# A change to a kernel

A Trainium2 kernel in Tile for eight cores. Each change is traced through the code before it is run; then its result is given, and at the end why.

## The inputs

From the reference program:

~~~python
D_MODEL = 1024
BATCH = 1
SEQ = 1024
DEPTH = 1
CONV_CH = D_MODEL // 2
CONV_K = 3
N_HEADS = 8
HEAD_DIM = (D_MODEL // 2) // N_HEADS
N_KV_HEADS = 2
GQA = N_HEADS // N_KV_HEADS
N_BRANCH = 3
CMP_BLOCK = 32
CMP_STRIDE = 16
CMP_HIDDEN = 256
SEL_BLOCK = 64
SEL_TOP = 16
WINDOW = 512
Q_BLOCK = 128
D_FF = ((8 * D_MODEL // 3 + 255) // 256) * 256
NORM_EPS = 1e-6
kernel_name = "hymba_conv_nsa_alibi_block"
_drawn_inputs = setup_float32
def setup_float32(seed: int = 0) -> dict:
    key = jax.random.key(0)
    ks = jax.random.split(key, 20)
    nrm = jax.random.normal
    d_in = sum(_proj_sizes())
    f = jnp.float32
    return {
        "x": nrm(ks[0], (BATCH, SEQ, D_MODEL), f),
        "norm1_g": 1.0 + 0.1 * nrm(ks[1], (DEPTH, D_MODEL), f),
        "w_in": nrm(ks[2], (DEPTH, D_MODEL, d_in), f) * D_MODEL ** -0.5,
        "conv_w": nrm(ks[3], (DEPTH, CONV_K, CONV_CH), f) * CONV_K ** -0.5,
        "k_cmp_pos": 0.1 * nrm(ks[4], (DEPTH, CMP_BLOCK, HEAD_DIM), f),
        "k_cmp_w1": nrm(ks[5], (DEPTH, CMP_BLOCK * HEAD_DIM, CMP_HIDDEN), f) * (CMP_BLOCK * HEAD_DIM) ** -0.5,
        "k_cmp_w2": nrm(ks[6], (DEPTH, CMP_HIDDEN, HEAD_DIM), f) * CMP_HIDDEN ** -0.5,
        "v_cmp_pos": 0.1 * nrm(ks[7], (DEPTH, CMP_BLOCK, HEAD_DIM), f),
        "v_cmp_w1": nrm(ks[8], (DEPTH, CMP_BLOCK * HEAD_DIM, CMP_HIDDEN), f) * (CMP_BLOCK * HEAD_DIM) ** -0.5,
        "v_cmp_w2": nrm(ks[9], (DEPTH, CMP_HIDDEN, HEAD_DIM), f) * CMP_HIDDEN ** -0.5,
        "gn_conv_g": 1.0 + 0.1 * nrm(ks[10], (DEPTH, CONV_CH), f),
        "gn_nsa_g": 1.0 + 0.1 * nrm(ks[11], (DEPTH, N_HEADS * HEAD_DIM), f),
        "w_out": nrm(ks[12], (DEPTH, CONV_CH + N_HEADS * HEAD_DIM, D_MODEL), f) * (CONV_CH + N_HEADS * HEAD_DIM) ** -0.5,
        "norm2_g": 1.0 + 0.1 * nrm(ks[13], (DEPTH, D_MODEL), f),
        "w_gate": nrm(ks[14], (DEPTH, D_MODEL, D_FF), f) * D_MODEL ** -0.5,
        "w_up": nrm(ks[15], (DEPTH, D_MODEL, D_FF), f) * D_MODEL ** -0.5,
        "w_down": nrm(ks[16], (DEPTH, D_FF, D_MODEL), f) * D_FF ** -0.5,
        "norm_f_g": 1.0 + 0.1 * nrm(ks[17], (D_MODEL,), f),
    }
def setup_float32(seed=0):
    import zlib
    import numpy as np
    out = dict(_drawn_inputs(seed))
    spreads = {}
    factors = {'k_cmp_pos': 8.0}
    for name, (base, spread) in spreads.items():
        noise = np.random.default_rng([zlib.crc32(name.encode()), seed]).standard_normal(out[name].shape)
        drawn = base * np.exp(spread * noise) if base else spread * noise
        out[name] = __import__('jax').numpy.asarray(drawn.astype(out[name].dtype))
    for name, factor in factors.items():
        out[name] = (out[name] * factor).astype(out[name].dtype)
    return out
def setup_inputs():
    return {k: jnp.asarray(v).astype(jnp.bfloat16) for k, v in setup_float32(0).items()}
~~~

## The kernel

This version passes the check below. Parts that the changes do not touch are left out, as marked.

~~~python
import numpy as np
import ml_dtypes
import concourse.bass as bass
from concourse import mybir
from concourse.libnrt import PhysicalAddress
from concourse.masks import make_identity
from concourse.replica_groups import get_dma_mask_from_physical, logical_to_physical_core_id
AF = mybir.ActivationFunctionType
ALU = mybir.AluOpType
AX = mybir.AxisListType
BF = mybir.dt.bfloat16
F32 = mybir.dt.float32
GROUPS = [list(range(8))]
# ... lines 14 to 31 left out
    to = logical_to_physical_core_id(base + arm.logical % 8, arm.node_id_4)
    return sum(bin(get_dma_mask_from_physical(logical_to_physical_core_id(base + r, arm.node_id_4), to)).count("1")
               for r in senders)
def _tables():
# ... lines 36 to 38 left out
    for h in range(8):
        s = 2.0 ** -(h + 1)
        qc[h] = np.stack([np.full(1024, s), np.full(1024, s), -s * 32.0 * (j // 32), -s * (j % 32)])
    ce = 16 * np.arange(63) + 31
    kcc = np.stack([np.ones(63), 32.0 * (ce // 32), ce % 32, np.ones(63), np.ones(63)])
    a = np.arange(128)
    mu = np.where(a[None, :] > a[:, None], NEG, 0.0)
    mw = np.where(a[None, :] <= a[:, None], NEG, 0.0)
    t = np.arange(1024)
    mc = np.where(ce[None, :] > t[:, None], NEG, 0.0)
    mcq = mc.reshape(8, 128, 63).transpose(1, 0, 2).reshape(128, 504)
    masks = np.concatenate([mu, mu.T, mw, mw.T, mcq], axis=1)
    hm = np.ones((8, 2))
    hm[0] = 0.0
    c = lambda v: np.ascontiguousarray(v).astype(ml_dtypes.bfloat16)
    return c(kc), c(qc), c(kcc), c(masks), c(mc.T), np.ascontiguousarray(hm).astype(np.float32)
def kernel(tc, ins, outs):
    nc = tc.nc
    out = outs[0]
    kc_np, qc_np, kcc_np, masks_np, mct_np, hm_np = _tables()
    t_kc = nc.inline_tensor(kc_np, name="t_kc")
    t_qc = nc.inline_tensor(qc_np, name="t_qc")
    t_kcc = nc.inline_tensor(kcc_np, name="t_kcc")
# ... lines 62 to 67 stand in the diff
    w_up = ins["w_up"][0].rearrange("(k p) c -> p k c", p=128)
    w_down = ins["w_down"][0].rearrange("(k p) c -> p k c", p=128)
    with tc.sbuf_pool(name="sb", bufs=1) as sb, tc.sbuf_pool(name="wk", bufs=2) as wk, \
            tc.psum_pool(name="pp", bufs=2) as pp:
        def ps_a(name, dt=F32, shape=None):
            return pp.tile(shape or [128, 512], dt, name=name, tag="pa", bufs=3)
        def ps_b(name, dt=F32, shape=None):
            return pp.tile(shape or [128, 512], dt, name=name, tag="pb", bufs=2)
        def ps_o(name, dt=F32, shape=None):
            return pp.tile(shape or [128, 512], dt, name=name, tag="po", bufs=1)
        def sml(name, dt=F32, shape=None):
            return pp.tile(shape or [128, 512], dt, name=name, tag="sml", bufs=1)
        def mid(name, dt=F32, shape=None):
            return pp.tile(shape or [128, 512], dt, name=name, tag="mid", bufs=1)
# ... lines 82 to 85 left out
        def hold(ins_, on, cls=DC.Sync):
            tc.add_manual_dep(ins_.ins, on.ins.name, mybir.DependencyInfo(cls, DR.DATA), reason="load order")
        def ld(dst, src, on=None):
            d = nc.sync.dma_start(out=dst, in_=src)
            if on is not None:
                hold(d, on)
            return d
# ... lines 93 to 95 left out
        warm = sb.tile([128, 512], BF, name="warm")
        nc.vector.memset(warm[:], 0.0)
# ... lines 98 to 100 left out
        nc.vector.memset(ones[:], 1.0)
        x_sb = sb.tile([128, 1024], BF, name="x_sb", tag="t8")
        ld(x_sb[:], ins["x"][0, bass.ds(pid * 128, 128), :])
        wkv = sb.tile([128, 8, 792], BF, name="wkv", tag="B")
        wq = wslot("wq", "A")
        for half in range(2):
            ld(wkv[:, half * 4:half * 4 + 4], w_in[:, half * 4:half * 4 + 4, 2048:2840])
        vec2 = sb.tile([44, 128], BF, name="vec2")
        ld(vec2[0:12, :], ins["conv_w"].rearrange("o k (r f) -> (o k r) f", f=128))
# ... lines 110 to 117 stand in the diff
        kas = {b: sb.tile([128, 1024], BF, name="ka" + b) for b in "sw"}
        kac = sb.tile([128, 63], BF, name="kac")
        for one in (*kas.values(), *qas.values(), kac):
            nc.vector.memset(one[64:128, :], 0.0)
        for b in "swc":
            ld(qas[b][65:69, :], t_qc[bass.ds(pid, 1)].rearrange("o r t -> (o r) t"))
        for b in "sw":
            ld(kas[b][64:69, :], t_kc[:, :])
        ld(kac[64:69, :], t_kcc[:, :])
        xh = sb.tile([2, 1024], BF, name="xh", tag="t2")
        hoff = nc.sync.snap((pid * 128 + 1022) % 1024)
        ld(xh[:], ins["x"][0, bass.ds(hoff, 2), :])
        hm = sb.tile([2, 1], F32, name="hm")
        ld(hm[:], t_hm[bass.ds(pid, 1), :].rearrange("o t -> t o"))
        vecs = sb.tile([24, 128], BF, name="vecs")
        nc.scalar.dma_start(out=vecs[0:8, :], in_=ins["norm1_g"].rearrange("o (r f) -> (o r) f", f=128))
        nc.scalar.dma_start(out=vecs[8:16, :], in_=ins["norm2_g"].rearrange("o (r f) -> (o r) f", f=128))
        nc.scalar.dma_start(out=vecs[16:20, :], in_=ins["gn_conv_g"].rearrange("o (r f) -> (o r) f", f=128))
        nc.scalar.dma_start(out=vecs[20:24, :], in_=ins["gn_nsa_g"].rearrange("o (r f) -> (o r) f", f=128))
        wact = sb.tile([128, 1], F32, name="wact")
        nc.scalar.activation(wact[:], warm[:, 0:1], AF.Exp)
        idt = sb.tile([128, 128], BF, name="idt")
        make_identity(nc, idt[:])
# ... lines 141 to 143 left out
        nc.gpsimd.memset(vac[:, 64:65], 1.0)
        w2 = {kind: sb.tile([32, 8, 64], BF, name="w2" + kind) for kind in ("k", "v")}
        masks = sb.tile([128, 1016], BF, name="masks")
        mU, mUT, mW, mWT = (masks[:, i * 128:(i + 1) * 128] for i in range(4))
        mC = masks[:, 512:1016]
        mCT = sb.tile([63, 1024], BF, name="mCT")
        def rstd(ss, n, width, name):
            ms = sb.tile([n, 1], F32, name=name + "_ms")
            nc.gpsimd.tensor_scalar(ms[:], ss, 1.0 / width, EPS, op0=ALU.mult, op1=ALU.add)
# ... lines 153 to 161 stand in the diff
        r1 = rstd(ss1[:], 128, 1024, "n1")
        u = sb.tile([128, 1024], BF, name="u", tag="t3")
        nc.vector.tensor_scalar(u[:], x_sb[:], r1[:], None, op0=ALU.mult)
        pv = sml("pv", BF, [128, 24])
        nc.tensor.transpose(pv[:], vecs[:], idt[0:24, 0:24])
        vT = sb.tile([128, 24], F32, name="vT")
        nc.vector.tensor_copy(vT[:], pv[:])
        g1T, g2T, gcT, gnT = vT[:, 0:8], vT[:, 8:16], vT[:, 16:20], vT[:, 20:24]
        uT = sb.tile([128, 8, 130], BF, name="uT")
        ptrs = [ps_a("ptr", BF, [128, 4, 128]) for _ in range(2)]
        for k in range(8):
            nc.tensor.transpose(ptrs[k // 4][:, k % 4], u[:, k * 128:(k + 1) * 128], idt[:])
        nc.vector.tensor_tensor(uT[:, 0:4, 2:130], ptrs[0][:], g1T[:, 0:4].unsqueeze(2).to_broadcast([128, 4, 128]), op=ALU.mult)
        for k in range(4, 8):
            nc.scalar.activation(uT[:, k, 2:130], ptrs[1][:, k - 4], AF.Copy, scale=g1T[:, k:k + 1])
# ... lines 177 to 181 left out
        for a in (2, 3, 0, 1):
            pk = ps_a("pk", F32, [128, 128])
# ... lines 184 to 197 left out
        with tc.collective(replica_groups=GROUPS, shared_outs=[ckr[:]], sems=1, stream="c") as cc:
            (s0,) = cc.sems
            cc.remote_dma_broadcast_einops(ckr[:], cx[:].rearrange("p a t -> p (a t)"), remote_sem=s0, repeat="R p f -> S p R f")
            cc.wait_inc(s0, 16, acquire=[ckr[:]])
# ... lines 202 to 219 left out
        for e in range(2):
            qxe = nc.scalar.activation(qx[:, 4 + e:8:2], pqs[1][e * 64:e * 64 + 64], AF.Copy, scale=0.125)
        vr = sb.tile([128, 8, 134], BF, name="vr")
        rt = lambda ap: ap.rearrange("p (r t) -> p r t", t=128)
        with tc.collective(replica_groups=GROUPS, shared_outs=[vr[:], qas["w"][:], kas["s"][:], kas["w"][:]], sems=4, stream="a") as cc:
            s0, s1, s2, s3 = cc.sems
            P2P = "R p S f -> S p R f"
            cc.remote_dma_broadcast_einops(rt(kas["s"][0:64, :]), kx[:, :, 0], remote_sem=s0, rearrange=P2P)
            cc.remote_dma_broadcast_einops(rt(kas["w"][0:64, :]), kx[:, :, 1], remote_sem=s1, rearrange=P2P)
            cc.remote_dma_broadcast_einops(vr[:], vx[:], remote_sem=s2, rearrange=P2P)
            cc.remote_dma_broadcast_einops(rt(qas["w"][0:64, :]), qx[:], remote_sem=s3, rearrange=P2P)
            cc.wait_inc(s0, 16, acquire=[kas["s"][:]])
            cc.wait_inc(s1, 16, acquire=[kas["w"][:]])
            cc.wait_inc(s2, 16, acquire=[vr[:]])
            xw = cc.wait_inc(s3, 16, acquire=[qas["w"][:]])
        pv2 = sml("pv2", BF, [128, 44])
        nc.tensor.transpose(pv2[:], vec2[:], idt[0:44, 0:44])
        cwT = sb.tile([128, 12], F32, name="cwT")
        nc.vector.tensor_copy(cwT[:], pv2[:, 0:12])
        posT = sb.tile([128, 32], BF, name="posT")
        nc.vector.tensor_copy(posT[:], pv2[:, 12:44])
        for a in range(4):
# ... lines 242 to 262 stand in the diff
        def gelu():
            nc.vector.tensor_tensor(h2[:], hv[:], hv[:], op=ALU.mult)
            nc.vector.tensor_scalar(h3[:], h2[:], 0.044715, 1.0, op0=ALU.mult, op1=ALU.add)
            nc.vector.tensor_tensor(h2[:], h3[:], hv[:], op=ALU.mult)
            nc.scalar.activation(h3[:], h2[:], AF.Tanh, scale=GC)
# ... lines 268 to 278 stand in the diff
            rh = rstd(ssh[:], 2, 1024, "nh")
            rhm = sb.tile([2, 1], F32, name="rhm")
            nc.vector.tensor_tensor(rhm[:], rh[:], hm[:], op=ALU.mult)
            uh = sb.tile([2, 1024], BF, name="uh", tag="t1")
            nc.vector.tensor_scalar(uh[:], xh[:], rhm[:], None, op0=ALU.mult)
            return uh
        def halo2(uh):
            pth = sml("pth", BF, [128, 8, 2])
            for k in range(8):
                nc.tensor.transpose(pth[:, k], uh[:, k * 128:(k + 1) * 128], idt[0:2, 0:2])
            nc.vector.tensor_tensor(uT[:, :, 0:2], pth[:], g1T.unsqueeze(2).to_broadcast([128, 8, 2]), op=ALU.mult)
        def cmp_kv():
            pkc = sml("pkc", F32, [64, 63])
            for r in range(8):
                nc.tensor.matmul(pkc[:], w2["k"][:, r], hr[:, r, 0:63], start=r == 0, stop=r == 7)
            last = nc.vector.tensor_scalar(kac[0:64, :], pkc[:], 0.5, None, op0=ALU.mult)
            pvc = sml("pvc", F32, [63, 64])
            for r in range(8):
                nc.tensor.matmul(pvc[:], hr[:, r, 63:126], w2["v"][:, r], start=r == 0, stop=r == 7)
            nc.vector.tensor_scalar(vac[:, 0:64], pvc[:], 0.5, None, op0=ALU.mult)
            return last
        o_x = sb.tile([128, 2, 8, 64], BF, name="o_x", tag="t6")
        o_acc = sb.tile([128, 8, 64], F32, name="o_acc", tag="t2")
        gcol = {"s": 131, "w": 132, "c": 130}
        vcol = {"s": 0, "w": 65}
        def add_group(i0, b, po, mode):
            isl = slice(i0, i0 + 4)
            pos = wk.tile([128, 4, 65], F32, name="pos", bufs=2)
            nc.scalar.copy(pos[:], po[:])
            rec = wk.tile([128, 4], F32, name="rec", bufs=4)
            if b == "c":
                nc.vector.tensor_scalar(rec[:], pos[:, :, 64], 1e-30, None, op0=ALU.max)
                nc.vector.reciprocal(rec[:], rec[:])
            else:
                nc.vector.reciprocal(rec[:], pos[:, :, 64])
            cf = wk.tile([128, 4], F32, name="cf", bufs=4)
            nc.vector.tensor_tensor(cf[:], rec[:], vr[:, isl, gcol[b]], op=ALU.mult)
            cfb = cf[:].unsqueeze(2).to_broadcast([128, 4, 64])
            if mode == "first":
                nc.gpsimd.tensor_tensor(o_acc[:, isl], pos[:, :, 0:64], cfb, op=ALU.mult)
            elif mode == "mid":
                tmp = wk.tile([128, 4, 64], F32, name="tmp", bufs=2)
                nc.gpsimd.tensor_tensor(tmp[:], pos[:, :, 0:64], cfb, op=ALU.mult)
                nc.gpsimd.tensor_tensor(o_acc[:, isl], tmp[:], o_acc[:, isl], op=ALU.add)
            else:
                tmp = wk.tile([128, 4, 64], F32, name="tmp", bufs=2)
# ... lines 325 to 335 stand in the diff
            js = keys(b, i)
            n = len(js) * 128
            nch = (n + 511) // 512
            nm = wk.tile([128, 1], BF, name="nm", bufs=6)
            part = wk.tile([128, 2], F32, name="part", bufs=4) if nch > 1 else None
            for c in range(nch):
                c0, cw = c * 512, min(512, n - c * 512)
                k0 = js[0] * 128 + c0
                ps = ps_a("ps")
                extra = []
                if c == nch - 1:
                    extra.append((cw - 128, mU))
                if c == 0 and b == "w" and i >= 4:
                    extra.append((0, mW))
                for ei, (eo, em) in enumerate(extra):
# ... lines 351 to 362 stand in the diff
            nc.scalar.copy(qas[b][64:65, i * 128:(i + 1) * 128], pr[64:65, :])
        def stage_b(b, i):
            qt = qas[b][:, i * 128:(i + 1) * 128]
            js = keys(b, i)
            pe = wk.tile([128, 1024], BF, name="pe", tag="b2", bufs=6)
            probs[b, i] = pe
            for c in range(0, len(js), 4):
                jc = js[c:c + 4]
                pt = ps_b("pt")
                for jj, j in enumerate(jc):
                    em = mUT if j == i else (mWT if (b == "w" and j == i - 4) else None)
                    dst = pt[:, jj * 128:(jj + 1) * 128]
                    nc.tensor.matmul(dst, kas[b][:, j * 128:(j + 1) * 128], qt, start=True, stop=em is None)
                    if em is not None:
                        nc.tensor.matmul(dst, idt[:], em, start=False, stop=True)
                nc.scalar.activation(pe[:, c * 128:(c + len(jc)) * 128], pt[:, 0:len(jc) * 128], AF.Exp)
        def stage_c(b, i, po):
            js = keys(b, i)
            pe = probs[b, i]
            for jj, j in enumerate(js):
# ... lines 383 to 397 stand in the diff
        def conv_mm(c, bi):
            if bi == 0:
                conv_ps[c] = mid("pc", F32, [128, 390])
            nm_ = ("cc", "ch", "cb")[bi]
            for k in range(8):
                nc.tensor.matmul(conv_ps[c][:, bi * 130:bi * 130 + 130], wc[nm_][:, k, c * 128:(c + 1) * 128], uT[:, k, :], start=k == 0, stop=k == 7)
        def conv_ew(c):
            pc = conv_ps[c]
            ccs = wk.tile([128, 390], F32, name="ccs", tag="b2", bufs=6)
            nc.scalar.copy(ccs[:], pc[:])
            nc.vector.tensor_tensor(ccs[:, 130:260], ccs[:, 0:130], ccs[:, 130:260], op=ALU.mult)
            uu = ccs[:, 130:260]
            t0 = wk.tile([128, 3, 128], F32, name="t0", tag="b2", bufs=6)
            nc.vector.tensor_scalar(t0[:, 0], uu[:, 0:128], cwT[:, c:c + 1], None, op0=ALU.mult)
            for q in (1, 2):
                nc.vector.scalar_tensor_tensor(t0[:, q], uu[:, q:q + 128], cwT[:, 4 * q + c:4 * q + c + 1], t0[:, q - 1], op0=ALU.mult, op1=ALU.add)
            y = ccs[:, 0:128]
            nc.vector.tensor_tensor(y, t0[:, 2], ccs[:, 262:390], op=ALU.mult)
            nc.gpsimd.tensor_tensor(ysq[:, c], y, y, op=ALU.mult)
            nc.gpsimd.tensor_scalar(yg[:, c], y, gcT[:, c:c + 1], None, op0=ALU.mult)
        co = sb.tile([128, 1024], BF, name="co", tag="t1")
        rcs = []
        def conv_stat():
            pss = sml("pss", F32, [128, 1])
            for c in range(4):
                nc.tensor.matmul(pss[:], ysq[:, c], ones[:], start=c == 0, stop=c == 3)
            ssc = sb.tile([128, 1], F32, name="ssc")
            nc.vector.tensor_copy(ssc[:], pss[:])
            rcs.append(rstd(ssc[:], 128, 512, "nc"))
        def conv_out(d):
            pco = mid("pco")
            for c in range(4):
                nc.tensor.matmul(pco[:], yg[:, c], woc[:, c, d * 512:(d + 1) * 512], start=c == 0, stop=c == 3)
            nc.scalar.activation(co[:, d * 512:(d + 1) * 512], pco[:], AF.Copy, scale=rcs[0][:])
# ... lines 432 to 441 left out
        def cmp_max(hf):
            pr = sml("prc", F32, [65, 512])
            for i in range(4):
                nc.tensor.matmul(pr[64:65, i * 128:(i + 1) * 128], nmc[:, hf * 4 + i:hf * 4 + i + 1], idt[:], start=True, stop=True)
            nc.scalar.copy(qas["c"][64:65, hf * 512:hf * 512 + 512], pr[64:65, :])
        def cmp_b(hf):
            sl = slice(hf * 512, hf * 512 + 512)
            ptc = ps_b("ptc", F32, [63, 512])
            nc.tensor.matmul(ptc[:], kac[:], qas["c"][:, sl], start=True, stop=False, skip_group_check=True)
            nc.tensor.matmul(ptc[:], idt[0:63, 0:63], mCT[:, sl], start=False, stop=True, skip_group_check=True)
            nc.scalar.activation(pec[:, sl], ptc[:], AF.Exp)
        def cmp_c(hf, mode):
            po = ps_o("poc", F32, [128, 4, 65])
            for i in range(4):
                nc.tensor.matmul(po[:, i], pec[:, (hf * 4 + i) * 128:(hf * 4 + i + 1) * 128], vac[:], start=True, stop=True)
            add_group(hf * 4, "c", po, mode)
        units = [("w", i) for i in (7, 6, 5, 4)] + [("s", i) for i in (3, 2, 1, 0)] + \
                [("w", i) for i in (3, 2, 1, 0)] + [("s", i) for i in (4, 5, 6, 7)]
        pos_ = {}
        def do_c(n):
            b, i = units[n]
            if n % 4 == 0:
# ... lines 464 to 477 stand in the diff
            if n + 1 < 16:
                put_max(*units[n + 1])
            if n == 14:
# ... lines 481 to 490 stand in the diff
                ld(x2[:], ins["x"][0, bass.ds((pid // 2) * 256, 256), :].rearrange("(s p) d -> p s d", p=128))
                wgt = sb.tile([128, 8, 1408], BF, name="wgt")
                wut = sb.tile([128, 8, 1408], BF, name="wut")
                wds = [sb.tile([128, 4, 1024], BF, name="wd0", tag="A"), sb.tile([128, 4, 1024], BF, name="wd1", tag="B")]
                gf = sb.tile([128, 1024], BF, name="gf", tag="t3")
                for wt, wsrc in ((wgt, w_gate), (wut, w_up)):
                    ld(wt[:, :, 0:512], wsrc[:, :, 0:512])
            if n == 9:
# ... lines 499 to 512 stand in the diff
            if n == 13:
# ... lines 514 to 537 stand in the diff
        ov = o_r[:].rearrange("p s r f -> p s (r f)")
# ... lines 539 to 568 stand in the diff
                pu2 = ps_a("pu2", BF, [128, 4, 128])
                for k in range(4):
                    nc.tensor.transpose(pu2[:, k], u2[:, (hf * 4 + k) * 128:(hf * 4 + k + 1) * 128], idt[:])
                ks = slice(hf * 4, hf * 4 + 4)
                if hf:
                    nc.vector.tensor_tensor(u2T[:, ks, t * 128:(t + 1) * 128], pu2[:], g2T[:, ks].unsqueeze(2).to_broadcast([128, 4, 128]), op=ALU.mult)
                else:
                    for k in range(4):
                        nc.scalar.activation(u2T[:, k, t * 128:(t + 1) * 128], pu2[:, k], AF.Copy, scale=g2T[:, k:k + 1])
        act = sb.tile([128, 11, 256], BF, name="act")
        CH = ((0, 4), (4, 4), (8, 3))
        def gate_up(t, q):
            f0, nf = CH[q]
            tk = slice(t * 128, t * 128 + 128)
            cw = nf * 128
            pg = ps_a("pg")
            pu = ps_b("pu")
            for dst, wt in ((pg, wgt), (pu, wut)):
                for f in range(nf):
                    for k in range(8):
                        nc.tensor.matmul(dst[:, f * 128:(f + 1) * 128], wt[:, k, (f0 + f) * 128:(f0 + f + 1) * 128], u2T[:, k, tk], start=k == 0, stop=k == 7)
            th = wk.tile([128, 512], F32, name="th", tag="b2", bufs=6)
            nc.scalar.activation(th[:, 0:cw], pg[:, 0:cw], AF.Tanh, scale=0.5)
            sl_ = wk.tile([128, 512], F32, name="sl_", tag="b2", bufs=6)
            nc.vector.scalar_tensor_tensor(sl_[:, 0:cw], th[:, 0:cw], 1.0, pg[:, 0:cw], op0=ALU.add, op1=ALU.mult)
# ... lines 594 to 629 stand in the diff
                for arm in tc.SwitchCoreId([E.Pool], n=256):
                    r = arm.logical % 8
                    if r % 2 == t:
                        cc.remote_dma(allo[:, r // 2], fin[:], remote_sem=s0, **_to(arm, 0))
                    else:
                        cc.wait_entry_barrier(synchronizes=[allo[:]])
# ... lines 636 to 656 stand in the diff
        gate_up(1, 1)
        finish(0, mg)
        gate_up(1, 2)
        mg = down(1)
        finish(1, mg)
        order.__exit__(None, None, None)
~~~

## The check

Each version is built for the chip and then run in the instruction-level simulator with its race detector on. The run must end, and the outputs must be finite and agree with the reference within bounds. A version can fail by a data race, a semaphore race, a deadlock, NaN or inf, wrong values, a read of memory that it has not written, or a refusal by the build. The simulator fills memory that was never written with NaN and refuses most reads of bytes that still belong to an earlier tile. Tile gives a tile its slot at its first write; tiles of one tag take their slots in the order in which the code first writes them, while other ready work may be reordered; a deadlock over slots is found when the kernel is built.

## Change 1, to the kernel above

~~~diff
--- before.py
+++ after.py
@@ -62,6 +62,7 @@
     t_masks = nc.inline_tensor(masks_np, name="t_masks")
     t_mct = nc.inline_tensor(mct_np, name="t_mct")
     t_hm = nc.inline_tensor(hm_np, name="t_hm")
+    t_zero = nc.inline_tensor(np.zeros((1, 4096), ml_dtypes.bfloat16), name="t_zero")
     w_in = ins["w_in"][0].rearrange("(k p) c -> p k c", p=128)
     w_out = ins["w_out"][0].rearrange("(k p) c -> p k c", p=128)
     w_gate = ins["w_gate"][0].rearrange("(k p) c -> p k c", p=128)
@@ -110,8 +111,6 @@
         ld(vec2[12:28, :], ins["k_cmp_pos"].rearrange("o (r a) d -> (o r) (a d)", a=2))
         ld(vec2[28:44, :], ins["v_cmp_pos"].rearrange("o (r a) d -> (o r) (a d)", a=2))
         w1 = {kind: sb.tile([128, 16, 32], BF, name="w1" + kind) for kind in ("k", "v")}
-        for kind in ("k", "v"):
-            ld(w1[kind][:], ins[kind + "_cmp_w1"][0].rearrange("(j p) c -> p j c", p=128))
         for half in range(2):
             ld(wq[:, half * 4:half * 4 + 4], w_in[:, half * 4:half * 4 + 4, 1536:2048])
         qas = {b: sb.tile([128, 1024], BF, name="qa" + b) for b in "swc"}
@@ -153,9 +152,11 @@
             r = sb.tile([n, 1], F32, name=name + "_r")
             nc.gpsimd.tensor_tensor(r[:], ms[:], half_c[0:n], op=ALU.pow)
             return r
-        wps = mid("wps")
-        for _ in range(30):
-            nc.tensor.matmul(wps[:, 0:256], warm[:, 0:128], warm[:, 0:256], start=True, stop=True)
+        def keep_warm(n, w=256):
+            wps = mid("wps")
+            for _ in range(n):
+                nc.tensor.matmul(wps[:, 0:w], warm[:, 0:128], warm[:, 0:w], start=True, stop=True)
+        keep_warm(30)
         junk = sb.tile([128, 1024], BF, name="junk")
         ss1 = sb.tile([128, 1], F32, name="ss1")
         nc.scalar.activation(junk[:], x_sb[:], AF.Square, accum_out=ss1[:])
@@ -242,21 +243,21 @@
             nc.vector.tensor_copy(ck[:, a], ckr[:, :, a * 64:a * 64 + 64])
         ckf = ck[:].rearrange("p a r t -> p a (r t)")
         cb = sb.tile([32, 2], F32, name="cb")
-        pb = ps_a("pb", F32, [32, 2])
-        for ki, kind in enumerate(("k", "v")):
-            for j in range(16):
-                nc.tensor.matmul(pb[:, ki:ki + 1], w1[kind][:, j], posT[:, ki * 16 + j:ki * 16 + j + 1], start=j == 0, stop=j == 15)
-        nc.vector.tensor_copy(cb[:], pb[:])
-        ph = ps_a("ph", F32, [32, 4, 63])
-        for ki, kind in enumerate(("k", "v")):
-            for j in range(16):
-                nc.tensor.matmul(ph[:, ki * 2:ki * 2 + 2], w1[kind][:, j], ckf[:, ki * 2:ki * 2 + 2, j:j + 497:8], start=j == 0, stop=j == 15)
         gt = [sb.tile([32, 4, 63], F32, name=f"gt{q}") for q in range(3)]
         hv, h2, h3 = gt
-        for ki in range(2):
-            nc.scalar.activation(hv[:, ki * 2:ki * 2 + 2], ph[:, ki * 2:ki * 2 + 2], AF.Identity, bias=cb[:, ki:ki + 1])
-        nc.gpsimd.tensor_copy(qas["s"][0:64, :], qas["w"][0:64, :])
-        nc.gpsimd.tensor_copy(qas["c"][0:64, :], qas["w"][0:64, :])
+        def bias_mm():
+            pb = sml("pb", F32, [32, 2])
+            for ki, kind in enumerate(("k", "v")):
+                for j in range(16):
+                    nc.tensor.matmul(pb[:, ki:ki + 1], w1[kind][:, j], posT[:, ki * 16 + j:ki * 16 + j + 1], start=j == 0, stop=j == 15)
+            nc.vector.tensor_copy(cb[:], pb[:])
+        def hidden_mm():
+            ph = mid("ph", F32, [32, 4, 63])
+            for ki, kind in enumerate(("k", "v")):
+                for j in range(16):
+                    nc.tensor.matmul(ph[:, ki * 2:ki * 2 + 2], w1[kind][:, j], ckf[:, ki * 2:ki * 2 + 2, j:j + 497:8], start=j == 0, stop=j == 15)
+            for ki in range(2):
+                nc.scalar.activation(hv[:, ki * 2:ki * 2 + 2], ph[:, ki * 2:ki * 2 + 2], AF.Identity, bias=cb[:, ki:ki + 1])
         hsb = sb.tile([32, 2, 2, 63], BF, name="hsb")
         hx = sb.tile([32, 8, 2, 63], BF, name="hx")
         hr = sb.tile([32, 8, 126], BF, name="hr")
@@ -268,11 +269,12 @@
         def gelu2():
             nc.vector.scalar_tensor_tensor(hsb[:].rearrange("p k h n -> p (k h) n"), h3[:], 1.0, hv[:], op0=ALU.add, op1=ALU.mult)
             for h in range(2):
-                nc.vector.tensor_copy(hx[:, 4 * h:4 * h + 4], hsb[:, :, h].unsqueeze(1).to_broadcast([32, 4, 2, 63]))
+                hxe = nc.vector.tensor_copy(hx[:, 4 * h:4 * h + 4], hsb[:, :, h].unsqueeze(1).to_broadcast([32, 4, 2, 63]))
             with tc.collective(replica_groups=GROUPS, shared_outs=[hr[:]], sems=1, stream="c") as cc:
                 (s0,) = cc.sems
                 cc.remote_dma_broadcast_einops(hr[:], hx[:].rearrange("p s k n -> p s (k n)"), remote_sem=s0, rearrange="R p S f -> S p R f")
                 cc.wait_inc(s0, 16, acquire=[hr[:]])
+            return hxe
         def halo():
             ssh = sb.tile([2, 1], F32, name="ssh")
             nc.scalar.activation(junk[0:2], xh[:], AF.Square, accum_out=ssh[:])
@@ -325,11 +327,13 @@
                 nc.vector.tensor_tensor(tmp[:], pos[:, :, 0:64], cfb, op=ALU.mult)
                 for t in range(2):
                     two = lambda ap: ap.unsqueeze(2).to_broadcast([128, 2, 2, 64])
-                    nc.vector.tensor_tensor(o_x[:, t, i0:i0 + 4].rearrange("p (a e) f -> p a e f", e=2),
-                                            two(tmp[:, t::2]), two(o_acc[:, i0 + t:i0 + 4:2]), op=ALU.add)
+                    done = nc.vector.tensor_tensor(o_x[:, t, i0:i0 + 4].rearrange("p (a e) f -> p a e f", e=2),
+                                                   two(tmp[:, t::2]), two(o_acc[:, i0 + t:i0 + 4:2]), op=ALU.add)
+                return done
         def keys(b, i):
             return list(range(0 if b == "s" else max(0, i - 4), i + 1))
         maxes = {}
+        amax = {}
         probs = {}
         def stage_a(b, i):
             qt = qas[b][:, i * 128:(i + 1) * 128]
@@ -351,12 +355,13 @@
                     nc.tensor.matmul(ps[:, eo:eo + 128], idt[:], em, start=ei == 0, stop=False, skip_group_check=True)
                 nc.tensor.matmul(ps[:, 0:cw], qt, kas[b][:, k0:k0 + cw], start=not extra, stop=True, skip_group_check=True)
                 if nch == 1:
-                    nc.vector.tensor_reduce(nm[:], ps[:, 0:cw], axis=AX.X, op=ALU.max, negate=True)
+                    last = nc.vector.tensor_reduce(nm[:], ps[:, 0:cw], axis=AX.X, op=ALU.max, negate=True)
                 else:
                     nc.vector.tensor_reduce(part[:, c:c + 1], ps[:, 0:cw], axis=AX.X, op=ALU.max, negate=True)
             if nch > 1:
-                nc.vector.tensor_tensor(nm[:], part[:, 0:1], part[:, 1:2], op=ALU.min)
+                last = nc.vector.tensor_tensor(nm[:], part[:, 0:1], part[:, 1:2], op=ALU.min)
             maxes[b, i] = nm
+            amax[b, i] = last
         def put_max(b, i):
             pr = sml("pr", F32, [65, 128])
             nc.tensor.matmul(pr[64:65, :], maxes[b, i][:], idt[:], start=True, stop=True)
@@ -383,15 +388,15 @@
                 nc.tensor.matmul(po[:, i % 4], pe[:, jj * 128:(jj + 1) * 128], vr[:, j, vcol[b]:vcol[b] + 65],
                                  start=jj == 0, stop=jj == len(js) - 1)
         wc = {}
-        ld(masks[:, 512:1016], t_masks[:, 512:1016], on=xw)
-        ld(mCT[:], t_mct[:, :])
         for kind in ("k", "v"):
-            ld(w2[kind][:], ins[kind + "_cmp_w2"][0].rearrange("(r p) c -> p r c", p=32))
-        for ci, nm_ in enumerate(("cc", "ch", "cb")):
+            ld(w1[kind][:], ins[kind + "_cmp_w1"][0].rearrange("(j p) c -> p j c", p=128), on=qxe)
+        CONV = (("cc", 512), ("ch", 1024), ("cb", 0))
+        for ci, (nm_, c0) in enumerate(CONV):
             wc[nm_] = wslot("w" + nm_, "CDE"[ci])
-            c0 = {"cb": 0, "cc": 512, "ch": 1024}[nm_]
-            for hf in range(2):
-                ld(wc[nm_][:, hf * 4:hf * 4 + 4], w_in[:, hf * 4:hf * 4 + 4, c0:c0 + 512])
+        def conv_loads(hf, on):
+            for nm_, c0 in CONV:
+                ld(wc[nm_][:, :, hf * 256:hf * 256 + 256], w_in[:, :, c0 + hf * 256:c0 + hf * 256 + 256], on=on)
+        conv_loads(0, None)
         yg = sb.tile([128, 4, 128], BF, name="yg")
         ysq = sb.tile([128, 4, 128], BF, name="ysq")
         conv_ps = {}
@@ -464,14 +469,14 @@
                 pos_[n // 4] = ps_o("po", F32, [128, 4, 65])
             stage_c(b, i, pos_[n // 4])
             if n % 4 == 3:
-                add_group(i // 4 * 4, b, pos_[n // 4], ("first", "first", "mid", "last")[n // 4])
+                return add_group(i // 4 * 4, b, pos_[n // 4], ("first", "first", "mid", "last")[n // 4])
         LA = 3
         stage_a(*units[0])
-        gelu()
+        keep_warm(4)
         stage_a(*units[1])
-        gelu2()
         put_max(*units[0])
         stage_a(*units[2])
+        bias_mm()
         for n in range(16):
             if n + LA < 16:
                 stage_a(*units[n + LA])
@@ -481,10 +486,22 @@
                 cmp_c(1, "mid")
             elif n >= 2:
                 do_c(n - 2)
+            if n == 0:
+                hidden_mm()
+            if n == 1:
+                gelu()
+            if n == 2:
+                hxe = gelu2()
+                ld(masks[:, 512:1016], t_masks[:, 512:1016], on=hxe)
+                ld(mCT[:], t_mct[:, :])
+                for kind in ("k", "v"):
+                    ld(w2[kind][:], ins[kind + "_cmp_w2"][0].rearrange("(r p) c -> p r c", p=32))
+                conv_loads(1, None)
+            if n == 7:
+                ldev = cmp_kv()
             if n == 4:
-                ldev = cmp_kv()
                 woc = wslot("woc", "F", [128, 4, 1024])
-                ld(woc[:], w_out[:, 0:4], on=ldev)
+                ld(woc[:], w_out[:, 0:4], on=amax[units[5]])
                 won = wslot("won", "G", [128, 4, 1024])
                 ld(won[:], w_out[:, 4:8])
                 x2 = sb.tile([128, 2, 1024], BF, name="x2")
@@ -499,14 +516,18 @@
                 cmp_a()
             if n in (11, 12):
                 cmp_max(n - 11)
+            if n == 0:
+                uh = halo()
             if n == 1:
-                uh = halo()
-            if n == 2:
                 halo2(uh)
-            if n >= 4:
-                conv_mm((n - 4) // 3, (n - 4) % 3)
-                if (n - 4) % 3 == 2:
-                    conv_ew((n - 4) // 3)
+            if 2 <= n < 14:
+                conv_mm((n - 2) // 3, (n - 2) % 3)
+                if (n - 2) % 3 == 2:
+                    conv_ew((n - 2) // 3)
+            if n == 14:
+                conv_stat()
+            if n == 15:
+                conv_out(0)
             stage_b(*units[n])
             if n in (12, 13):
                 cmp_b(n - 12)
@@ -514,24 +535,24 @@
                 cmp_c(0, "last")
             if n == 14:
                 do_c(12)
+            if n == 15:
+                conv_out(1)
         do_c(14)
-        conv_stat()
-        do_c(15)
-        conv_out(0)
-        conv_out(1)
+        o_done = do_c(15)
+        keep_warm(8, 512)
         o_r = sb.tile([128, 2, 8, 64], BF, name="o_r", tag="t7")
         co2 = sb.tile([128, 2, 1024], BF, name="co2", tag="t4")
         with tc.collective(replica_groups=GROUPS, shared_outs=[o_r[:], co2[:]], sems=3, stream="o") as cc:
             s0, s1, s2 = cc.sems
-            for t, st in ((0, s0), (1, s2)):
-                cc.remote_dma_broadcast_einops(o_r[:, t], o_x[:, t], remote_sem=st, rearrange="R p S f -> S p R f")
             for arm in tc.SwitchCoreId([E.Pool], n=256):
                 r = arm.logical % 8
                 for q in (r ^ 1, r):
                     cc.remote_dma(co2[:, r % 2], co[:], remote_sem=s1, **_to(arm, q))
+            for t, st in ((0, s0), (1, s2)):
+                cc.remote_dma_broadcast_einops(o_r[:, t], o_x[:, t], remote_sem=st, rearrange="R p S f -> S p R f")
+            cc.wait_inc(s1, 32, acquire=[co2[:]])
             cc.wait_inc(s0, 16, acquire=[o_r[:, 0]])
             cc.wait_inc(s2, 16, acquire=[o_r[:, 1]])
-            cc.wait_inc(s1, 32, acquire=[co2[:]])
         hb = sb.tile([128, 2, 1024], F32, name="hb", tag="E")
         nc.vector.tensor_tensor(hb[:, 0], co2[:, 0], x2[:, 0], op=ALU.add)
         nc.gpsimd.tensor_tensor(hb[:, 1], co2[:, 1], x2[:, 1], op=ALU.add)
@@ -539,30 +560,36 @@
         h = sb.tile([128, 2, 1024], F32, name="h", tag="F")
         u2T = sb.tile([128, 8, 256], BF, name="u2T", tag="t5")
         outp = {}
-        def out_proj(t):
-            ssn = sb.tile([128, 1], F32, name=f"ssn{t}")
-            sq = nc.scalar.activation(junk[:, 0:512], ov[:, t], AF.Square, accum_out=ssn[:])
-            pot = ps_a("pot", BF, [128, 4, 128])
-            for c in range(4):
-                nc.tensor.transpose(pot[:, c], ov[:, t, c * 128:(c + 1) * 128], idt[:])
-            oT = wk.tile([128, 4, 128], BF, name="oT")
-            nc.vector.tensor_tensor(oT[:], pot[:], gnT.unsqueeze(2).to_broadcast([128, 4, 128]), op=ALU.mult)
-            rn = rstd(ssn[:], 128, 512, f"nn{t}")
-            ss2 = sb.tile([128, 2], F32, name=f"ss2{t}")
-            for d in range(2):
-                ds_ = slice(d * 512, (d + 1) * 512)
-                pno = ps_b("pno")
+        def out_proj():
+            pots, oTs, rns = [], [], []
+            for t in range(2):
+                ssn = sb.tile([128, 1], F32, name=f"ssn{t}")
+                nc.scalar.activation(junk[:, 0:512], ov[:, t], AF.Square, accum_out=ssn[:])
+                rns.append(rstd(ssn[:], 128, 512, f"nn{t}"))
+                pot = ps_a("pot", BF, [128, 4, 128])
                 for c in range(4):
-                    nc.tensor.matmul(pno[:], oT[:, c], won[:, c, ds_], start=c == 0, stop=c == 3)
-                nc.vector.scalar_tensor_tensor(h[:, t, ds_], pno[:], rn[:], hb[:, t, ds_], op0=ALU.mult, op1=ALU.add)
-                nc.scalar.activation(junk[:, ds_], h[:, t, ds_], AF.Square, accum_out=ss2[:, d:d + 1])
+                    nc.tensor.transpose(pot[:, c], ov[:, t, c * 128:(c + 1) * 128], idt[:])
+                oT = wk.tile([128, 4, 128], BF, name="oT")
+                nc.vector.tensor_tensor(oT[:], pot[:], gnT.unsqueeze(2).to_broadcast([128, 4, 128]), op=ALU.mult)
+                oTs.append(oT)
+            ss2 = sb.tile([128, 4], F32, name="ss2")
+            for t in range(2):
+                for d in range(2):
+                    ds_ = slice(d * 512, (d + 1) * 512)
+                    pno = (ps_b, ps_b, sml, ps_o)[t * 2 + d]("pno")
+                    for c in range(4):
+                        nc.tensor.matmul(pno[:], oTs[t][:, c], won[:, c, ds_], start=c == 0, stop=c == 3)
+                    nc.vector.scalar_tensor_tensor(h[:, t, ds_], pno[:], rns[t][:], hb[:, t, ds_], op0=ALU.mult, op1=ALU.add)
+                    nc.scalar.activation(junk[:, ds_], h[:, t, ds_], AF.Square, accum_out=ss2[:, t * 2 + d:t * 2 + d + 1])
+            keep_warm(8, 512)
+            return ss2
+        def norm2(t, ss2):
             ss2s = sb.tile([128, 1], F32, name=f"ss2s{t}")
-            nc.vector.tensor_tensor(ss2s[:], ss2[:, 0:1], ss2[:, 1:2], op=ALU.add)
+            nc.vector.tensor_tensor(ss2s[:], ss2[:, 2 * t:2 * t + 1], ss2[:, 2 * t + 1:2 * t + 2], op=ALU.add)
             r2 = rstd(ss2s[:], 128, 1024, f"n2{t}")
             u2 = wk.tile([128, 1024], BF, name="u2", tag="b2", bufs=6)
             nc.vector.tensor_scalar(u2[:], h[:, t], r2[:], None, op0=ALU.mult)
             outp[t] = u2
-            return sq
         def u2_turn(t):
             u2 = outp[t]
             for hf in range(2):
@@ -594,36 +621,40 @@
             nc.vector.tensor_tensor(act[:, f0:f0 + nf, tk], sl_[:, 0:cw].rearrange("p (a b) -> p a b", b=128),
                                     pu[:, 0:cw].rearrange("p (a b) -> p a b", b=128), op=ALU.mult)
         gots = sb.tile([128, 2, 1024], BF, name="gots", tag="t9")
+        PIECES = ((0, 512), (512, 256), (768, 256))
         def down(t):
-            mine = wk.tile([128, 1024], F32, name="mine", tag="f4", bufs=2)
+            mine = wk.tile([128, 1024], F32, name="mine", tag="f4", bufs=3)
             part = wk.tile([128, 1024], BF, name="part_dn", tag="b2", bufs=6)
             tk = slice(t * 128, t * 128 + 128)
-            pds = [sml("pd"), mid("pd2")]
-            with tc.collective(replica_groups=GROUPS, shared_outs=[gots[:, t]], sems=2, stream=f"d{t}") as cc:
-                for d in range(2):
-                    ds_ = slice(d * 512, (d + 1) * 512)
+            pds = [sml("pd"), mid("pd2"), ps_o("pd3")]
+            with tc.collective(replica_groups=GROUPS, shared_outs=[gots[:, t]], sems=3, stream=f"d{t}") as cc:
+                for d, (c0, cw) in enumerate(PIECES):
+                    ds_ = slice(c0, c0 + cw)
+                    pd = pds[d][:, 0:cw]
                     for f in range(11):
-                        nc.tensor.matmul(pds[d][:], act[:, f, tk], wds[f // 4][:, f % 4, ds_], start=f == 0, stop=f == 10)
-                    nc.scalar.activation(part[:, ds_], pds[d][:], AF.Copy, scale=0.5)
-                    nc.vector.scalar_tensor_tensor(mine[:, ds_], pds[d][:], 0.5, h[:, t, ds_], op0=ALU.mult, op1=ALU.add)
+                        nc.tensor.matmul(pd, act[:, f, tk], wds[f // 4][:, f % 4, ds_], start=f == 0, stop=f == 10)
+                    nc.scalar.activation(part[:, ds_], pd, AF.Copy, scale=0.5)
+                    nc.vector.scalar_tensor_tensor(mine[:, ds_], pd, 0.5, h[:, t, ds_], op0=ALU.mult, op1=ALU.add)
                     for arm in tc.SwitchCoreId([E.Pool], n=256):
                         cc.remote_dma(gots[:, t, ds_], part[:, ds_], remote_sem=cc.sems[d], **_to(arm, arm.logical % 8 ^ 1))
-                for d in range(2):
-                    cc.wait_inc(cc.sems[d], 16, acquire=[gots[:, t, d * 512:(d + 1) * 512]])
+                for d, (c0, cw) in enumerate(PIECES):
+                    cc.wait_inc(cc.sems[d], 16, acquire=[gots[:, t, c0:c0 + cw]])
             return mine
         allos = [sb.tile([128, 4, 1024], BF, name=f"allo{t}", tag="CD"[t]) for t in range(2)]
         def finish(t, mine):
-            hf_ = wk.tile([128, 1024], F32, name="hf_", tag="f4", bufs=2)
-            ss3 = sb.tile([128, 2], F32, name=f"ss3{t}")
-            for d in range(2):
-                ds_ = slice(d * 512, (d + 1) * 512)
-                nc.vector.tensor_tensor(hf_[:, ds_], mine[:, ds_], gots[:, t, ds_], op=ALU.add)
-                nc.scalar.activation(junk[:, ds_], hf_[:, ds_], AF.Square, accum_out=ss3[:, d:d + 1])
+            hfg = wk.tile([128, 1024], F32, name="hfg", tag="f4", bufs=3)
+            ss3 = sb.tile([128, 3], F32, name=f"ss3{t}")
+            for d, (c0, cw) in enumerate(PIECES):
+                ds_ = slice(c0, c0 + cw)
+                nc.vector.tensor_tensor(mine[:, ds_], mine[:, ds_], gots[:, t, ds_], op=ALU.add)
+                nc.scalar.activation(junk[:, ds_], mine[:, ds_], AF.Square, accum_out=ss3[:, d:d + 1])
+                nc.vector.tensor_tensor(hfg[:, ds_], mine[:, ds_], gf[:, ds_], op=ALU.mult)
             ss3s = sb.tile([128, 1], F32, name=f"ss3s{t}")
-            nc.vector.tensor_tensor(ss3s[:], ss3[:, 0:1], ss3[:, 1:2], op=ALU.add)
+            nc.vector.tensor_reduce(ss3s[:], ss3[:], axis=AX.X, op=ALU.add)
             r3 = rstd(ss3s[:], 128, 1024, f"n3{t}")
             fin = wk.tile([128, 1024], BF, name="fin", tag="b2", bufs=6)
-            nc.vector.scalar_tensor_tensor(fin[:], hf_[:], r3[:], gf[:], op0=ALU.mult, op1=ALU.mult)
+            nc.vector.tensor_scalar(fin[:, 0:576], hfg[:, 0:576], r3[:], None, op0=ALU.mult)
+            nc.scalar.activation(fin[:, 576:1024], hfg[:, 576:1024], AF.Copy, scale=r3[:])
             allo = allos[t]
             with tc.collective(replica_groups=GROUPS, shared_outs=[allo[:]], sems=1, stream=f"g{t}") as cc:
                 (s0,) = cc.sems
@@ -636,21 +667,22 @@
                     if r == 0:
                         cc.wait_inc(s0, _landed(arm, range(t, 8, 2)), acquire=[allo[:]])
             nc.sync.dma_start(out=out[0].rearrange("(r s p) f -> s p r f", p=128, s=2)[t], in_=allo[:])
-        got_o = out_proj(0)
-        out_proj(1)
         for c0, cw in ((512, 512), (1024, 384)):
             for wt, wsrc in ((wgt, w_gate), (wut, w_up)):
-                ld(wt[:, :, c0:c0 + cw], wsrc[:, :, c0:c0 + cw], on=got_o if c0 == 512 else None)
+                ld(wt[:, :, c0:c0 + cw], wsrc[:, :, c0:c0 + cw], on=o_done if c0 == 512 else None)
+        ss2 = out_proj()
+        norm2(0, ss2)
+        u2_turn(0)
+        norm2(1, ss2)
         wds.append(sb.tile([128, 4, 1024], BF, name="wd2", tag="G"))
         for q in range(3):
             ld(wds[q][:, 0:min(4, 11 - 4 * q)], w_down[:, 4 * q:min(11, 4 * q + 4)])
         ld(gf[:], ins["norm_f_g"][:].partition_broadcast(128))
-        u2_turn(0)
+        for t in range(2):
+            ld(allos[t][:].rearrange("p r f -> p (r f)"), t_zero[0].partition_broadcast(128))
         gate_up(0, 0)
         u2_turn(1)
         gate_up(0, 1)
-        for t in range(2):
-            nc.vector.memset(allos[t][:], 0.0)
         gate_up(0, 2)
         mg = down(0)
         gate_up(1, 0)
~~~

### Trace

1. The hunks in order.
   - `t_zero`: a new inline DRAM tensor, [1, 4096] bf16.
   - The `w1` loads leave the early load list.
   - `wps` becomes `keep_warm(n, w)`, PSUM tag `mid`.
   - The compression block becomes `bias_mm` (tag `sml`) and `hidden_mm` (tag `mid`). Two `nc.gpsimd.tensor_copy` lines into `qas["s"]` and `qas["c"]` leave.
   - `gelu2` returns `hxe`, `add_group` returns `done`, and `stage_a` stores `amax`.
   - `w1` loads are held on `qxe`, and the conv weight loads are split by column halves.
   - The unit loop is reordered: `hidden_mm`, `gelu`, `gelu2`, halo, `cmp_kv`, the conv steps.
   - Collective "o" sends `co` first.
   - `out_proj` and `norm2` are split. `pno` uses `pb`, `pb`, `sml`, `po`.
   - `down` uses three pieces and three semaphores, with `f4` at three slots.
   - `finish` uses `hfg`; `allos` are zeroed by DMA.

2. `keep_warm` and `mid`. The banks are 3 `pa`, 2 `pb`, 1 `po`, 1 `sml` and 1 `mid`, which makes 8, unchanged. In the printed lines `mid` is written in the order wps(30), wps(4), `ph` at n=0, `pc` from n=2, `pco` twice at n=15, wps(8), wps(8), `pd2`. `ph` is last read by the two Identity activations inside `hidden_mm`, before `pc` is written at n=2. `pc` for c=0 is opened at n=2 and last read by `conv_ew(0)` at n=4; c=1 opens at n=5. The last is c=3, at n=11 to 13. `pco` follows at n=15. No slot is requested while its holder still has a later reader, so no slot cycle closes here.

3. `warm` is written by `nc.vector.memset(warm[:], 0.0)` over all 512 columns, so `w=512` reads written bytes. The output is 512 fp32, one bank, the limit the Trainium skill's PSUM page gives for one matmul.

4. `w1`. It is now loaded after the first collectives, at `ld(w1[kind][:], ..., on=qxe)`. Its readers are `bias_mm`, traced after `stage_a(*units[2])`, and `hidden_mm` at n=0. Both follow the load in code. `qxe` is assigned by the ScalarE copy into `qx`, before the load. `posT` is written before both calls. Closed by the load line.

5. Who writes `qas["s"]` and `qas["c"]`? The printed writes are these:
   - `nc.vector.memset(one[64:128, :], 0.0)`: partitions 64 to 127 of each.
   - `ld(qas[b][65:69, :], ...)`: rows 65 to 68.
   - `put_max`: `nc.scalar.copy(qas[b][64:65, ...])`, row 64.
   - `cmp_max`: row 64 of `qas["c"]`.
   - the collective: `rt(qas["w"][0:64, :])`, rows 0 to 63 of `qas["w"]` only, and its `shared_outs` names `qas["w"]` only.
   
   Rows 0 to 63 of the other two came from `nc.gpsimd.tensor_copy(qas["s"][0:64, :], qas["w"][0:64, :])` and its `"c"` twin. Both are deleted in the 242 hunk.

6. Do they return anywhere? The added lines of that hunk are `bias_mm` and `hidden_mm`, which write `cb` and `hv`. The later hunks' additions write `hx`, `masks`, `mCT`, `w2`, `wc`, `uT`, `h`, `gots`, `hfg`, `fin` and `allos`. None names rows 0:64 of `qas["s"]` or `qas["c"]`. The left-out lines 202 to 219 stand before the collective that delivers `qas["w"]`, so they cannot copy its result. Lines 432 to 441 stand after `conv_out`, and the version before needed no second copy there. What they hold is not shown.

7. Are the rows read? `stage_a` takes `qt = qas[b][:, i * 128:(i + 1) * 128]`, all 128 partitions, as the stationary operand of `nc.tensor.matmul(ps[:, 0:cw], qt, kas[b]...)`. `units` begins with w7, w6, w5, w4, then s3. Before the loop, units 0 to 2 are `"w"`. At n=0 `stage_a(units[3])` is w4, still correct. At n=1 `stage_a(units[4])` is ("s", 3): it reads `qas["s"][:, 384:512]`, where rows 0 to 63 have no writer. `stage_b("s", 3)` at n=4 reads the same columns as moving operand, and `cmp_b` at n=12 reads `qas["c"][:, 0:512]`.

8. Could the unwritten rows be harmless? The contraction runs over 128 partitions, and `kas["s"][0:64]` holds real keys from the collective, so no zero masks them out. Rows 0 to 63 of the tile's slot hold the simulator's NaN fill. Could the slot have been given to `qas["w"]` as well, making the copies redundant? The tiles are named "qas", "qaw" and "qac" and coexist with different slopes in rows 65 to 68, so they are separate bytes. The finding stands: the matmul at n=1 reads memory nobody wrote.

9. The remaining unit-loop moves. `halo` at n=0 reads `xh` (tag `t2`); `o_acc` takes that tag at the first `add_group`, from `do_c(3)` at n=5. `halo2` at n=1 writes `uT[:, :, 0:2]` before `conv_mm` at n=2. `cmp_kv` at n=7 reads `w2` and `hr`, both provided at n=2, and its products are used from `cmp_a` at n=9 on. `conv_loads(1, None)` at n=2 fills columns 256 to 511; `conv_mm(2, 0)` first reads them at n=8. `amax[units[5]]` is set at n=2, before its use at n=4.

10. `out_proj`. The four `pno` tiles take two `pb` slots, `sml` and `po`; the last `po` holder was read in `do_c(15)`, and `conv_stat`'s `pss` is read at n=14. `ss2` is [128, 4], written at `t * 2 + d`, indices 0 to 3, and read in pairs. `rns` is filled for both t before use.

11. `down` and `finish`. The pieces 512, 256, 256 sum to 1024. Each has its own semaphore and one peer sender, waited at 16. `f4` is written in the order mine0, hfg0, mine1, hfg1; hfg1 takes mine0's slot, whose last read is in `finish(0)`, earlier. `fin` is split at 576, covering 0 to 1023. `ss3` has three written columns before `tensor_reduce`.

12. `allos`. Each is [128, 4, 1024] bf16, 8192 bytes per partition, the size of 4096 zeros broadcast by DMA from `t_zero`. Tags C and D were conv weights, finished by n=13. A source may repeat, per the Trainium skill's DMA page. The load precedes the collective in `finish`, which lists `allo` in `shared_outs`. Closed.

13. Weighing. Everything reordered closes on printed lines, and no build refusal or slot cycle was found. The deleted copies leave half the query rows of two branches without a writer. This is met on every schedule, at the first selected-branch score matmul. NaN in the scores would follow from that read, so the unwritten read comes first. The forecast is a failure by reading never-written memory.

Verdict before the run: it reads memory that it has not written, or goes out of bounds (chance of passing: 3 in 100).

### Result

The version read memory that it had not written, or went out of bounds.

~~~text
concourse.bass_interp.WorkerFailure: Worker process crashed during simulation: 1 (exit code 1), 2 (exit code 1), 3 (exit code 1), 4 (exit code 1), 5 (exit code 1), 6 (exit code 1), 7 (exit code 1), 8 (exit code 1)
Worker 1 raised RuntimeError: Attempt to read data for sbuf tensor qas_127 (id: 15) accessed memory that's partially uninitialized
(The other workers' errors are in this exception's `raised`, and on stderr.)
~~~

## Trying a fix

Steps 5 to 7 found it. The message's qas_127 is the tile built as "qa" + "s": partially uninitialized because rows 0 to 63 lost their copy. The tile qac lost its twin. Only worker 1's text is printed. Both copies return, traced after the collective and before every reader.

~~~diff
--- before.py
+++ after.py
@@ -259,4 +259,6 @@
             for ki in range(2):
                 nc.scalar.activation(hv[:, ki * 2:ki * 2 + 2], ph[:, ki * 2:ki * 2 + 2], AF.Identity, bias=cb[:, ki:ki + 1])
+        nc.gpsimd.tensor_copy(qas["s"][0:64, :], qas["w"][0:64, :])
+        nc.gpsimd.tensor_copy(qas["c"][0:64, :], qas["w"][0:64, :])
         hsb = sb.tile([32, 2, 2, 63], BF, name="hsb")
         hx = sb.tile([32, 8, 2, 63], BF, name="hx")
~~~

The copies write all 1024 columns of rows 0 to 63 in both tiles, after the collective's acquire of qas["w"] and ahead of the first selected and compressed reads. They need no new tile, bank or semaphore. The remaining risk is a fault that the early stop hid, in the reordered collective "o", the three-piece exchange or the DMA zeroing of allos. The trace closes those on printed lines, so a pass is likely. Chance of passing: 86 in 100.

The patched version passed the check.

The pass confirms that the missing copies were the fault and that the reordered loop, the sends and the DMA zeroing meet no further failure in the simulator; the patched version was not run on a chip. The patch cures the fault and orders only true dependences. The try says that the trace closes the reordered collective "o" on printed lines. It does not: step 1 only names that reordering, and no later step follows it. The patch takes back just the deletion of the two lines. They could also stand anywhere between the collective "a" and `stage_a(*units[2])`, ahead of the loop.

## Why change 1 failed

The deciding rule is that every partition an input operand of a plain matmul names must have been written, and a matmul operand takes its partitions from the slice. It comes from the check's text, which refuses a read of unwritten memory. Before the change, the two Pool copies stood ahead of the first `stage_a` and protected these rows.

A chip would be harmed too (not run): the contraction multiplies stale bytes in rows 0 to 63 with real keys in `kas["s"][0:64, :]` and `kac[0:64, :]`, so the selected and compressed branches would be wrong.

The trace in hindsight. The forecast was right, by the real cause. Step 5, listing every printed writer of rows 0 to 63, decided it, and step 7 placed the first printed read at n=1 correctly.

Step 8 is false in "with different slopes in rows 65 to 68": the loop over `"swc"` loads those rows of all three tiles from the same entry, `t_qc[bass.ds(pid, 1)]`, so they are equal. The tiles are still separate bytes, as their separate names say, so the finding stands.

Step 13 is false in "Everything reordered closes on printed lines": no step traced collective "o". Its printed lines keep the three semaphores and their totals of 16, 32 and 16. Here `cc.wait_inc` declares a count that the later uses of its buffers wait for, so the new order of sends and waits leaves those uses ordered.

The list in step 6 of what the later additions write is incomplete: they also write `w1`, `o_x`, `nm` and `mine`, among others. None of the printed additions writes rows 0 to 63 of these two tiles, so its finding stands.

Step 6 rested partly on left-out lines 432 to 441. The message settles that they do not write all those rows of `qas["s"]` before the read; for `qas["c"]` it shows nothing. The patched version's pass settles the doubts on banks, slots and semaphores for the build and the simulator only.

To carry over. When a change moves a block into functions, list every statement the old block held and find each in the new code, above all copies that fill part of a tile whose other rows are written elsewhere.
